# A change to a kernel

A Trainium2 kernel in raw Bass. Each change is traced through the code before it is run; then its result is given, and at the end why.

## The inputs

From the reference program:

~~~python
D_MODEL = 1024
BATCH = 1
SEQ = 512
DEPTH = 2
N_MIXERS = 2
MIX_WIDTH = D_MODEL
X_WIDTH = D_MODEL // 4
N_X_HEADS = 4
X_HEAD_DIM = X_WIDTH // N_X_HEADS
SEQ_MIX_WIDTH = MIX_WIDTH - X_WIDTH
LIN_HEAD_DIM = 128
N_LIN_HEADS = SEQ_MIX_WIDTH // LIN_HEAD_DIM
CONV_WIDTH = 4
CHUNK = 64
SB_HEAD_DIM = 64
N_SB_HEADS = SEQ_MIX_WIDTH // SB_HEAD_DIM
SB_BLOCK = 128
N_MEM = 256
D_FF = 4 * D_MODEL
EPS = 1e-6
N_A_LAYERS = (DEPTH + 1) // 2
N_B_LAYERS = DEPTH // 2
IN_A = 4 * SEQ_MIX_WIDTH + 2 * N_LIN_HEADS + X_WIDTH
IN_B = 3 * SEQ_MIX_WIDTH + X_WIDTH
DEPTH_2 = 1
HG_HEADS = 8
HG_DK = 128
HG_DV = D_MODEL // HG_HEADS
HG_KW = HG_HEADS * HG_DK
HG_VW = HG_HEADS * HG_DV
HG_CHUNK = 32
CONV_WIDTH_2 = D_MODEL
CONV_K = 31
IN_SIZES = (HG_KW, HG_KW, HG_VW, HG_VW, CONV_WIDTH_2, CONV_WIDTH_2, D_MODEL, D_MODEL)
IN_SPLITS = tuple(int(s) for s in np.cumsum(IN_SIZES)[:-1])
N_IN = sum(IN_SIZES)
PEER_HEADS = 8
PEER_NKEYS = 128
PEER_EXPERTS = PEER_NKEYS * PEER_NKEYS
def setup_inputs(seed=0):
    out = dict(first_inputs(seed))
    for name, value in second_inputs(seed + 1).items():
        if name != "x":
            out[name + "_2"] = value
    return out
def setup_inputs(seed=0):
    import zlib
    import numpy as np
    out = dict(_drawn_inputs(seed))
    spreads = {}
    factors = {'mem_norm': 3.521,
     'dt_bias_a': 8.0,
     'ada_b_2': 7.698,
     'norm1_g_2': 8.0,
     'lb_logits_2': 3.765,
     'hg_norm_g_2': 8.0,
     'conv_b_2': 64.0,
     'conv_ln_g_2': 64.0,
     'conv_ln_b_2': 64.0,
     'norm2_g_2': 40.023,
     'final_g_2': 7.812}
    for name, (base, spread) in spreads.items():
        noise = np.random.default_rng([zlib.crc32(name.encode()), seed]).standard_normal(out[name].shape)
        drawn = base * np.exp(spread * noise) if base else spread * noise
        out[name] = jnp.asarray(drawn.astype(out[name].dtype))
    for name, factor in factors.items():
        out[name] = (out[name] * factor).astype(out[name].dtype)
    return out
~~~

## The kernel

This version passes the check below. Parts that the changes do not touch are left out, as marked.

~~~python
from contextlib import ExitStack
import concourse.bass as bass
from concourse import mybir
F32 = mybir.dt.float32
F32R = mybir.dt.float32r
U32 = mybir.dt.uint32
ALU = mybir.AluOpType
ACT = mybir.ActivationFunctionType
AX_X = mybir.AxisListType.X
P = 128
SEQ = 512
D = 1024
DT = D // P
TT = SEQ // P
# ... lines 15 to 19 left out
MW = D - XW
MT = MW // P
# ... lines 22 to 24 left out
SD = 64
CONV_A = 4
NMEM = 256
FF = 4 * D
# ... lines 29 to 35 left out
TOPK = 16
# ... lines 37 to 39 left out
UNIT_N = 256
QUARTERS = 4
QT = FF // P // QUARTERS
HALVES = 4
# ... lines 44 to 66 left out
        self.sem, self.n, self.bank, self.use = sem, n, bank, use
class Unit:
    def __init__(self, u, src, cols, slot, load, before):
        self.u, self.src, self.cols = u, src, cols
        self.slot, self.load, self.before = slot, load, before
        self.then, self.split, self.own, self.high, self.space = None, None, None, None, None
def build(nc, a, out):
    ctx = ExitStack()
    with ctx:
        def sb(name, shape, dt=F32):
            return ctx.enter_context(nc.sbuf_tensor(name, shape, dt))
        def sem(name):
            return ctx.enter_context(nc.semaphore(name))
# ... lines 80 to 88 left out
        with nc.sbuf_tensor("split_arena", [P, ARENA], F32R) as split_arena:
            pass
        arena = sb("arena", [P, ARENA])
# ... lines 92 to 122 left out
        def region(off, tiles, width=SEQ):
            return arena[:, off:off + tiles * width].rearrange("p (t n) -> p t n", n=width)
        landed = [sem(f"weights_landed{i}") for i in range(RING)]
        half_done = sem("half_unit_done")
        row_done = sem("row_summed")
        psum_full = sem("psum_full")
# ... lines 129 to 138 left out
        units = []
        def aux(bank):
            count["aux"] += 1
            uses[bank] += 1
            return Tile(psum_full, count["aux"], bank, uses[bank])
        slot_units = [[] for _ in range(RING)]
        def unit(src, cols=UNIT_N, slot=None):
            slot = len(units) % RING if slot is None else slot
            held = slot_units[slot]
            u = Unit(len(units), src, cols, slot, len(held) + 1, held[-1] if held else None)
            held.append(u)
            units.append(u)
            return u
        def half_tile(u, half, bank):
            uses[bank] += 1
            return Tile(half_done, 2 * u.u + half + 1, bank, uses[bank])
# ... lines 155 to 166 left out
        def close_ada():
            first = ada_tiles[-1].end if ada_tiles else 0
            t = half_tile(ada_units[-1], 1, 5)
            t.first, t.end = first, 2 * len(ada_units)
            ada_tiles.append(t)
        def column_units(w, first, n, ada=False):
            us = []
            for j in range(n):
                us.append(unit(w[first // UNIT_N + j]))
# ... lines 176 to 210 left out
        def plan_mlp(l):
            m = {"norm": aux(4), "first": len(units)}
            up, down = [a[w][4 * QUARTERS * l:4 * QUARTERS * (l + 1)] for w in ("w_up", "w_down")]
            for q in range(QUARTERS):
# ... lines 215 to 218 left out
                if q == 0:
                    m["units"], m["up_tiles"], m["down_tiles"] = uu + du, ut, dt
# ... lines 221 to 294 left out
        out_units, out_tiles, post = [], [], []
        def plan_out(w):
            u, t = column_units(w, 0, D // UNIT_N)
            out_units.append(u)
# ... lines 299 to 302 left out
        mlps = [plan_mlp(0)]
# ... lines 304 to 306 left out
        for first in [3 * MW] + [UNIT_N * j for j in range(3 * MW // UNIT_N)]:
            attn_all.append(unit(a["w_in_b"][first // UNIT_N]))
# ... lines 309 to 311 left out
        ub, sq_units, sv_units = attn_all[0], attn_all[1:1 + 2 * MW // UNIT_N], attn_all[1 + 2 * MW // UNIT_N:]
# ... lines 313 to 315 left out
        sq_tiles = []
# ... lines 317 to 324 left out
        for j, u in enumerate(sq_units):
            for h in range(2):
                sq_tiles.append(half_tile(u, h, (2 * j + h) % 4))
                plan_beside(1, 2 * j + h)
        sv_tiles = []
        for j, u in enumerate(sv_units):
            for h in range(2):
                sv_tiles.append(half_tile(u, h, SV_BANKS[2 * j + h]))
            if j == 0:
                plan_beside(1, 2 * len(sq_units))
        close_ada()
        attn_units = [ub] + sq_units
# ... lines 337 to 349 stand in the diff
                stick[h - 1]["out"] = aux(7 if h < SH else 6)
            elif h and h % 2 == 0:
                stick[h - 2]["out"] = stick[h - 1]["out"] = aux(6 + (h // 2 - 1) % 2)
        plan_out(a["w_out"][D // UNIT_N:])
        mlps.append(plan_mlp(1))
        norms.append(aux(4))
        w2 = a["w_in_2"]
        Z_Q, Z_F, Z_I, Z_G, Z_CA, Z_CB, Z_GA, Z_GB = [D * i for i in range(8)]
        glu_units, glu_tiles = [], []
        for j in range(D // UNIT_N):
            for first, b in ((Z_CA, 0), (Z_CB, 2)):
                u = unit(w2[first // UNIT_N + j])
# ... lines 362 to 398 left out
        def held_unit(j, place, load):
            u = Unit(len(units), wq[j], UNIT_N, None, load, None)
            u.space = place
            units.append(u)
            return u
        def same_unit(u):
            v = Unit(len(units), None, u.cols, u.slot, u.load, None)
            v.space = u.space
            units.append(v)
# ... lines 408 to 422 left out
        first_tiles.append([half_tile(first_units[0], h, h) for h in range(2)])
# ... lines 424 to 436 left out
        def first(u):
# ... lines 438 to 441 left out
        first(reload_unit(5, 0, rest_units[0]))
        rest(2)
        first(reload_unit(6, 1, rest_units[1]))
        first(held_unit(7, 0, 2))
# ... lines 446 to 475 left out
        q_f = region(0, LH)
        k_f = region(LH * SEQ, LH)
        v_f = region(2 * LH * SEQ, LH)
        gate_f = region(3 * LH * SEQ, LH)
        intra_f = region(4 * LH * SEQ, LH)
        kdec_f = region(5 * LH * SEQ, LH)
        memq_f = region(6 * LH * SEQ, XT)
# ... lines 483 to 487 left out
        spare = region(A_SMALL + 2 * SEQ, 8)
# ... lines 489 to 493 left out
        prob_of = [x.rearrange("p a (b m) -> p (a b) m", m=NMEM) for x in (gate_f[:, 0:2, :], region(6 * LH * SEQ - 2 * SEQ, 2))]
        prob_t_of = [gate_f[:, 2:4, :], region(A_SMALL, 2)]
        l2_sq = [sqb[:, 0, :], sqb[:, 1, :], Y[:, 6, :]]
        l2_rstd = [rstd[:, 0, :], rstd[:, 1, :], Y[:, 7, :]]
        qkv = [region(0, 3 * LH)[:, i, :] for i in range(3 * LH)]
# ... lines 499 to 508 left out
        M_HID = 2 * HALVES * 1024
        hid_hi, hid_lo = [split_region(M_HID + i * QT * SEQ, QT) for i in range(2)]
        in_hi, in_lo = [split_region(M_HID + (2 * QT + i * DT) * SEQ, DT) for i in range(2)]
        branch_sq = [region(M_HID, DT), region(M_HID + DT * SEQ, DT)]
        SPARE = [M_HID + (QT - 2) * SEQ, M_HID + (2 * QT - 2) * SEQ]
        def shifted_w(first, spare, turn=0):
            def w(n):
                i = n - first
# ... lines 517 to 520 left out
        mlp_w = [shifted_w(m["units"][0].split, SPARE) for m in mlps]
        def later_w(l):
            return lambda n: weight_pair((n - mlps[l]["units"][0].split - 1) % HALVES)
# ... lines 524 to 526 left out
        MIX_ORDER = list(range(MT, DT)) + list(range(MT))
        mixed_in = each(H)[0:MT] + each(memq_f)
        low_in = each(split_H)[0:MT] + cross_lo
        high_in = [each(split_region(4 * LH * SEQ, DT)), each(split_region(A_SMALL + 2 * SEQ, DT))]
        def column_w(n):
            at = (A_SMALL + 2 * SEQ, A_SMALL + 6 * SEQ, 4 * LH * SEQ + DT * SEQ)[n % 3]
            return split_arena[:, at:at + 1024], split_arena[:, at + 1024:at + 2048]
        def branch_w(n):
            n -= out_units[1][0].split
            hi, lo = ((6 * LH * SEQ - 1024, A_SMALL), (M_HID, M_HID + 1024), (M_HID + 2048, M_HID + 3072))[n % 3]
            return split_arena[:, hi:hi + 1024], split_arena[:, lo:lo + 1024]
        branch_ws = [column_w, branch_w]
        sq_f = region(M_HID, MT)
        sk_f = region(M_HID + MT * SEQ, MT)
        sv_tok = arena[:, M_HID + 2 * MT * SEQ:M_HID + (2 * MT + LH) * SEQ].rearrange("p (t w) -> p t w", w=MW)
# ... lines 542 to 547 stand in the diff
        attn_last = (arena[:, A_SMALL + 7 * SEQ:A_SMALL + 8 * SEQ], rstd[:, 1, 0:3 * P], sqb[:, 1, 0:2 * P],
                     sqb[:, 1, 2 * P:3 * P])
        attn_of = [[attn_f[:, TT * i + j, j * P:] for j in range(TT)] for i in range(2)] + [attn_last]
        below = [[Y[:, TT + 2 * i + j, :] for j in range(2)] for i in range(2)]
        memq_of = [memq_f, memq_f]
        mem_f = region(LH * SEQ, DT, NMEM)
        mem_n = region(2 * LH * SEQ, DT, NMEM)
        mod_part = [x.rearrange("p (b n) -> p b n", n=UNIT_N) for x in (Y[:, 5, :], sqb[:, 0, :])]
        PAD = CONV_B - 1
        glu = arena[:, 0:DT * (SEQ + PAD)].rearrange("p (t n) -> p t n", n=SEQ + PAD)
        A2 = DT * (SEQ + PAD)
        hq_f, yb_f, hb_f, hv_f = [region(A2 + i * DT * SEQ, DT) for i in range(4)]
        hk_f = zga_f = region(0, DT)
        F2 = A2 + 4 * DT * SEQ
        hs_f = region(F2, 8)
# ... lines 563 to 587 left out
        pq_f = region(0, HP)
# ... lines 589 to 653 left out
        in_high = sem("input_high_ready")
# ... lines 655 to 679 left out
        h_pairs = sem("level_pair_ready")
        h_tail = sem("chunk_decay_ready")
        h_kd = sem("decayed_key_ready")
        h_qd = sem("hgrn_query_ready")
        merged = sem("merged_ready")
        spilled = [sem(f"gate_tile_stored{i}") for i in range(SPILL)]
        zgb_back = sem("branch_gate_landed")
        zg_back = sem("output_gate_landed")
        zga_back = sem("mixer_gate_landed")
        key_ready = sem("hgrn_key_ready")
        s_keys = sem("keys_landed")
        held_landed = [sem(f"held_query_landed{i}") for i in range(3)]
# ... lines 692 to 697 stand in the diff
        soft_out = sem("gate_exp_ready")
        row_landed = [sem(f"row_landed{i}") for i in range(len(row_slots))]
        diag_ready = sem("diagonals_ready")
        dot_ready = sem("row_dot_ready")
        gelu_ready = sem("row_gelu_ready")
        gate_norm = sem("gates_normalized")
        gates_act = sem("gate_logs_ready")
        tok_exp = sem("token_decay_ready")
        def full(eng, t):
            eng.wait_ge(t.sem, t.n)
        def have(eng, t):
            eng.wait_ge(bank_out[t.bank], t.use)
        def stick_score(t, j):
            return psum[t.bank][:, j * P:] if j < TT - 1 else psum[t.bank][:, 0:P]
# ... lines 712 to 735 left out
        def blk(ap, n):
            return ap[:, n * P:(n + 1) * P]
# ... lines 738 to 758 left out
        def _(sp):
            sp.dma_start(mem_f, a["mem"]).then_inc(s_mem, 16)
            def load(u):
                if u.before and u.before.split is not None:
                    sp.wait_ge(split_ready, u.before.split + 2)
                elif u.before:
                    sp.wait_ge(half_done, 2 * (u.before.u + 1))
                sp.dma_start(ring[:, u.slot, 0:u.src.shape[1]], u.src).then_inc(landed[u.slot], 16)
            def load_mlp(l):
                up, down = [a[w][4 * QUARTERS * l:4 * QUARTERS * (l + 1)] for w in ("w_up", "w_down")]
                with sp.Fori(0, QUARTERS) as i:
                    for j, u in enumerate(mlps[l]["units"]):
                        src = up[bass.ds(i * 4 + j, 1)] if j < 4 else down[bass.ds(i * 4 + (j - 4), 1)]
                        sp.wait_ge(half_done, i * 16 + 2 * (u.before.u + 1))
                        sp.dma_start(ring[:, u.slot, :], src.rearrange("o p n -> p (o n)")).then_inc(landed[u.slot], 16)
            load(units[0])
            for i, s_ in enumerate(s_x):
                sp.dma_start(X[:, 4 * i:4 * i + 4, :], a["x"][:, 4 * i:4 * i + 4, :]).then_inc(s_, 16)
# ... lines 777 to 783 stand in the diff
                load(u)
            sp.wait_ge(half_done, 2 * (wide_units[-1].u + 1))
            for s_ in spilled:
                sp.wait_ge(s_, 16 * (3 * DT // SPILL))
            sp.dma_start(yb_f, gates_dram[0:DT].rearrange("k p n -> p k n")).then_inc(zgb_back, 16)
            sp.dma_start(H[:, :, :], gates_dram[2 * DT:3 * DT].rearrange("k p n -> p k n")).then_inc(zg_back, 16)
            for h in range(HH):
                sp.wait_ge(h_kd, h + 1)
                sp.dma_start(zga_f[:, h, :], gates_dram[DT + h]).then_inc(zga_back, 16)
                if h % 2:
                    load(ya_units[h // 2])
            sp.wait_ge(mix_ready, LH + HH)
            for i, keys in enumerate(keys_t):
                sp.dma_start(keys, a["peer_keys_2"][:, PH * P * i:PH * P * (i + 1)]).then_inc(s_keys, 16)
            for u in wo_units:
                load(u)
            for u in first_units[0:2]:
                load(u)
            sp.wait_ge(half_done, 2 * (wo_units[-1].u + 1))
            sp.dma_start(y_flat[:, D:3 * D], first_units[2].src).then_inc(held_landed[0], 16)
            sp.dma_start(pq_f[:, PH:, P:P + UNIT_N], first_units[3].src.rearrange("p (k n) -> p k n", n=UNIT_N)).then_inc(
                held_landed[1], 16)
            sp.dma_start(y_flat[:, 3 * D:4 * D], first_units[4].src[:, 0:D]).then_inc(held_landed[2], 16)
            sp.dma_start(x_tok, first_units[4].src[:, D:2 * D]).then_inc(held_landed[2], 16)
            for u in first_units[FIRST:PH - 1]:
                load(u)
            sp.wait_ge(half_done, 2 * (rest_units[2].u + 1))
            sp.dma_start(y_flat[:, D:3 * D], first_units[PH - 1].src).then_inc(held_landed[0], 16)
            for n in range(TT):
                for x in range(2):
                    sp.wait_ge(out_ready, 2 * n + x + 1)
                    sp.dma_start(out[0, n * P:(n + 1) * P, 512 * x:512 * (x + 1)], h_tok[:, n, 512 * x:512 * (x + 1)]).then_inc(
                        stored, 16)
            sp.wait_ge(stored, 32 * TT)
        @block.gpsimd
        def _(pool):
# ... lines 820 to 842 left out
            def scale_modulation(u):
                pool.wait_ge(landed[u.slot], 16 * u.load)
# ... lines 845 to 876 left out
            for l in range(DEPTH):
                if l:
                    done = [2 * u.u + h + 1 for u in attn_units for h in range(2)]
                    for i, (u, h) in enumerate((u, h) for u in attn_units for h in range(2)):
                        place = (half_done, done[i - HALVES] if i >= HALVES else 2 * attn_units[0].u + i + 1 - HALVES)
                        waits = [(landed[u.slot], 16 * u.load), place]
# ... lines 883 to 885 left out
                for u in out_units[l]:
                    for h in range(2):
                        low_half(u, h, branch_ws[l])
                for i, (u, h) in enumerate((u, h) for u in mlps[l]["units"] for h in range(2)):
# ... lines 890 to 893 left out
                    else:
                        split_half(u, h, mlp_w[l], ((landed[u.slot], 16 * u.load),
                                                    (half_done, 2 * u.u + h + 1 - (HALVES + 1 if i <= 2 * HALVES else HALVES))),
                                   u.own + h + 1)
                with pool.Fori(0, QUARTERS - 1) as i:
                    for u in mlps[l]["second"]:
                        for h in range(2):
                            split_half(u, h, later_w(l), ((landed[u.slot], i * 32 + 16 * u.load),
                                                     (half_done, i * 16 + 2 * u.u + h + 1 - HALVES)),
                                       i * 16 + u.own + h + 1)
            for i, (u, h) in enumerate((u, h) for u in wide_units for h in range(2)):
                back = QT if i < 4 else i - 3 if i < WIDE_FOUR + 2 else i - 1
                waits = [(landed[u.slot], 16 * u.load), (half_done, 2 * wide_units[0].u + (back if i >= 4 else -back))]
# ... lines 907 to 909 left out
            pool.wait_ge(half_done, 2 * (wide_units[-1].u + 1))
            for h in range(HH):
                pool.wait_ge(cum_ready, h + 1)
                for lv in range(LEVELS):
                    half = 1 << lv
                    b = hb_f[:, h, :].rearrange("p (n w) -> p n w", w=2 * half)
                    dif = h_dif[:, lv % 2, :].rearrange("p (n w) -> p n w", w=2 * half)
# ... lines 917 to 919 left out
                    mid = b[:, :, half - 1:half].to_broadcast([P, SEQ // (2 * half), half])
                    pool.tensor_tensor(dif[:, :, 0:half], mid, b[:, :, 0:half], ALU.subtract)
                    pool.tensor_tensor(dif[:, :, half:], b[:, :, half:], mid, ALU.subtract).then_inc(h_sub, 1)
# ... lines 923 to 935 left out
            for i, (u, h) in enumerate(((u, h) for u in ya_units[2:] + wo_units for h in range(2)), 4):
                t = hg[HH - 1]["o"]
                place = ((bank_out[t.bank], t.use) if i < OUT_SLOTS else
                         (half_done, 2 * ya_units[0].u + i + 1 - (4 if 8 <= i < 10 else OUT_SLOTS)))
                split_half(u, h, out_w, ((landed[u.slot], 16 * u.load), place), u.own + h + 1)
            for r in range(NROW):
# ... lines 942 to 949 left out
                elif slot_of[r] >= 8:
                    pool.wait_ge(half_done, 2 * (rest_units[rest_order[-1]].u + 1))
# ... lines 952 to 955 left out
        def _(pe):
# ... lines 957 to 985 left out
            def query_landed(u):
                pe.wait_ge(landed[u.slot] if u.space is None else held_landed[u.space], 16 * u.load)
            def project(us, tiles, rhs, width=SEQ, ready=None):
                for j, u in enumerate(us):
                    pe.wait_ge(landed[u.slot], 16 * u.load)
# ... lines 991 to 993 left out
            def product(u, h, t, rhs, width=SEQ, ready=None):
# ... lines 995 to 999 left out
                m.then_inc(half_done, 1)
            def modulation(u):
# ... lines 1002 to 1004 left out
                c = 2 * u.ada - t.first
# ... lines 1006 to 1008 left out
                for h in range(2):
                    pe.matmul(psum[t.bank][:, c + h:c + h + 1], mod_part[u.layer][:, u.ada % 2, h * P:(h + 1) * P], ones[:, 0:1],
                              start=True, stop=True).then_inc(half_done, 1)
# ... lines 1012 to 1014 left out
            def turn(t, parts):
                free(pe, t)
                at = 0
                for src in parts:
                    r, c = src.shape
                    m = pe.transpose(psum[t.bank][0:c, at:at + r], src, ident[0:r, 0:r])
                    at += r
                m.then_inc(psum_full, 1)
            def cross_scores(l, x):
                r = slice((x % 2) * XD, (x % 2) * XD + XD)
# ... lines 1025 to 1058 left out
            def split_steps(n, w, t, a_hi, a_lo, k, first, last):
                hi, lo = [x.rearrange("p (k n) -> p k n", n=P)[:, k, :] for x in w(n)]
                pe.matmul(psum[t.bank][:], hi, a_hi[k], start=first, stop=False)
                pe.matmul(psum[t.bank][:], lo, a_hi[k], start=False, stop=False)
                return pe.matmul(psum[t.bank][:], hi, a_lo[k], start=False, stop=last)
            def split_product(u, h, w, t, a_hi, a_lo, ready=None, order=range(DT)):
                for i, k in enumerate(order):
# ... lines 1066 to 1068 left out
                m.then_inc(half_done, 1)
            def split_first(us, w, tiles, a_hi, a_lo, ready, order=range(DT), part=slice(0, DT)):
                for i, k in list(enumerate(order))[part]:
                    ready(i)
                    for j, t in enumerate(tiles):
# ... lines 1074 to 1079 left out
                        if i == DT - 1:
                            m.then_inc(half_done, 1)
            def split_out(l):
                us, tiles, w = out_units[l], out_tiles[l], branch_ws[l]
# ... lines 1084 to 1095 left out
            def mlp(l):
                m = mlps[l]
                keep_clock(m["up_tiles"][0])
                split_first(m["units"], mlp_w[l], m["up_tiles"][0:HALVES], each(in_hi), each(in_lo),
                            lambda k: pe.wait_ge(in_split, IN_MLP[l] + k + 1))
                total_sum(m["norm"], Y)
                def quarter(i, first, w):
# ... lines 1103 to 1105 left out
                    for n in range(first, 8):
                        u, h, t = m["units"][n // 2], n % 2, m["up_tiles"][n]
                        begin(u, h, t)
                        split_product(u, h, w, t, each(in_hi), each(in_lo))
                    u = m["units"][4]
                    for k in range(DT):
                        pe.wait_ge(up_ready, i * QT + (FT * l + k + 1))
                        for h, t in enumerate(m["down_tiles"][0:2]):
# ... lines 1114 to 1116 left out
                            if k == DT - 1:
                                x.then_inc(half_done, 1)
                    for n in range(2, 8):
                        u, h, t = m["units"][4 + n // 2], n % 2, m["down_tiles"][n]
# ... lines 1121 to 1123 left out
                with pe.Fori(1, QUARTERS) as i:
# ... lines 1125 to 1130 left out
            def memory_values(l, between=None):
                uv = kv_units[l][1]
                pe.wait_ge(landed[uv.slot], 16 * uv.load)
                for n in range(2):
# ... lines 1135 to 1141 left out
                    m.then_inc(half_done, 1)
# ... lines 1143 to 1148 left out
            pe.wait_ge(landed[head_unit.slot], 16 * head_unit.load)
# ... lines 1150 to 1153 left out
            m.then_inc(half_done, 2)
# ... lines 1155 to 1166 left out
            for i, t in enumerate(qkv_tiles):
# ... lines 1168 to 1177 left out
                if i == 1:
                    pe.wait_ge(beta_ready, 1)
                    pe.wait_ge(gates_ready, 1)
                    turn(head_turn, [blk(head_rows[0:HC], n) for n in range(TT)])
# ... lines 1182 to 1188 left out
            for g, d in enumerate(delta):
                heads = range(g * GH, (g + 1) * GH)
                for j, h in enumerate(heads):
# ... lines 1192 to 1197 left out
                    for t, rhs in ((kk, k_f), (qk, q_f)):
                        free(pe, t)
                        for n in range(TT):
                            m = pe.matmul(blk(psum[t.bank], n), blk(k_f[:, h, :], n), blk(rhs[:, h, :], n), start=True,
# ... lines 1202 to 1206 left out
                for lv in range(LEVELS):
                    for j in range(GH):
# ... lines 1209 to 1211 left out
                        for n in range(TT):
                            m = pe.matmul(blk(psum[t.bank], n), blk(B_t[j], n), blk(T_t[j], n) if lv else ident[:],
# ... lines 1214 to 1217 left out
                    for j in range(GH):
# ... lines 1219 to 1223 left out
                        if lv < LEVELS - 1:
                            tx = d["TX"][lv][j]
                            for n in range(TT):
                                m = pe.matmul(blk(psum[tx.bank], n), blk(U_t[j], n), blk(X_t[j], n), start=True, stop=True)
                            m.then_inc(psum_full, 1)
                        for n in range(TT):
                            m = pe.matmul(blk(psum[t.bank], n), blk(X_t[j], n), blk(U_t[j], n), start=True, stop=True)
                        m.then_inc(psum_full, 1)
                for j, h in enumerate(heads):
                    turn(d["kturn"][j], [blk(k_f[:, h, :], n) for n in range(TT)])
                    turn(d["vturn"][j], [blk(v_f[:, h, :], n) for n in range(TT)])
                for j, h in enumerate(heads):
# ... lines 1236 to 1239 left out
                    for n in range(TT):
                        m = pe.matmul(blk(psum[t.bank], n), blk(U_t[j], n), blk(L_t[j], n), start=True, stop=True)
# ... lines 1242 to 1245 left out
                    for n in range(TT):
                        m = pe.matmul(blk(psum[t.bank], n), blk(B_t[j], n), blk(U_t[j], n), start=True, stop=True)
# ... lines 1248 to 1251 left out
            for n, st in enumerate(scan):
                for g in range(2):
                    if n:
# ... lines 1255 to 1257 left out
                        for j in range(GH):
                            h = g * GH + j
                            m = pe.matmul(blk(psum[t.bank], j), blk(k_f[:, h, :], n), state[:, h, :], start=True, stop=True)
                        m.then_inc(psum_full, 1)
                for g in range(2):
# ... lines 1263 to 1266 left out
                    for j in range(GH):
                        h = g * GH + j
                        if n:
                            pe.matmul(blk(psum[t.bank], j), state[:, h, :], blk(q_f[:, h, :], n), start=True, stop=False)
                        m = pe.matmul(blk(psum[t.bank], j), blk(v_f[:, h, :], n), blk(intra_f[:, h, :], n), start=n == 0,
                                      stop=True)
                    m.then_inc(psum_full, 1)
                    if n < TT - 1:
                        t = st["sd"][g]
                        free(pe, t)
                        for j in range(GH):
                            h = g * GH + j
                            m = pe.matmul(blk(psum[t.bank], j), blk(kdec_f[:, h, :], n), blk(v_f[:, h, :], n), start=True,
# ... lines 1280 to 1285 left out
            split_first([ub], attn_w, memq_tiles[1] + sq_tiles[0:1], each(split_Y), each(attn_lo),
                        lambda k: pe.wait_ge(in_split, IN_ATTN + k + 1))
            total_sum(norms[2], H)
            def token_factors():
                free(pe, factor_turn)
                for n in range(TT):
                    m = pe.matmul(psum[factor_turn.bank][:, n:n + 1], blk(rstd[0:1, 0, :], n), ones[0:1, 0:1], start=True,
                                  stop=True)
                m.then_inc(psum_full, 1)
            for i, t in enumerate(sq_tiles[1:], 1):
                j, h = divmod(i, 2)
                u = sq_units[j]
                pe.wait_ge(split_ready, u.split + h + 1)
                free(pe, t)
                split_product(u, h, attn_w, t, each(split_Y), each(attn_lo))
                if i == 1:
                    for t in memq_tiles[1]:
                        have(pe, t)
                    token_factors()
                if h:
                    modulation(attn_all[j].then)
# ... lines 1307 to 1318 stand in the diff
                if j == len(sv_units) - 1:
                    for t in sq_tiles:
                        have(pe, t)
                    stick_scores(0)
                pe.wait_ge(landed[u.slot], 16 * u.load)
                for h in range(2):
                    t = sv_tiles[2 * j + h]
                    free(pe, t)
                    for n in range(2):
                        for k in range(DT):
                            m = pe.matmul(psum[t.bank][:, n * UNIT_N:(n + 1) * UNIT_N], blk(H[:, k, :], 2 * h + n),
                                          block_of(u, k, 0, UNIT_N), start=k == 0, stop=k == DT - 1)
                    m.then_inc(half_done, 1)
                modulation(attn_all[len(sq_units) + j].then)
                for what, x in beside(len(sq_tiles) + j - 1) if j < 2 else ():
# ... lines 1334 to 1338 left out
            def stick_sums(h):
                sp_h, below_h = soft_f[:, TT * (h % 2):TT * (h % 2) + TT, :], below[h % 2]
                pe.wait_ge(below_ready, h + 1)
                for j in STICK_ORDER:
                    t = stick[h]["sum"][j]
                    if j < TT - 1:
                        free(pe, t)
                    m = pe.matmul(stick_score(t, j), neg_tri[:], sp_h[:, j, j * P:], start=False, stop=j == TT - 1,
# ... lines 1347 to 1352 left out
            def stick_out(heads):
                t = stick[heads[0]]["out"]
                free(pe, t)
                pe.wait_ge(attn_ready, TT * (heads[-1] + 1))
                for j in range(TT):
                    for h in heads:
                        r = slice((h % 2) * SD, (h % 2) * SD + SD)
                        m = pe.matmul(psum[t.bank][r, j * P:], sv_tok[:, j, h * SD:(h + 1) * SD], attn_of[h % 3][j],
# ... lines 1361 to 1395 left out
            def hgrn_kv(h):
# ... lines 1397 to 1400 left out
                for n in range(TT - 1):
                    m = pe.matmul(blk(psum[t.bank], n), blk(h_kdt, n), blk(hv_f[:, h, :], n), start=True, stop=True)
                m.then_inc(psum_full, 1)
            def hgrn_out(h):
# ... lines 1405 to 1409 left out
                for n in range(TT):
                    if n:
                        pe.matmul(blk(psum[t.bank], n), blk(h_state, n - 1), blk(hq_f[:, h, :], n), start=True, stop=False)
                    m = pe.matmul(blk(psum[t.bank], n), blk(hv_f[:, h, :], n), blk(h_score[:, h % 2, :], n), start=n == 0,
# ... lines 1414 to 1423 left out
            for h in range(HH):
                def branch(k):
                    u, t = yb_units[h // 2], yb_tiles[h]
                    if k == 0:
                        pe.wait_ge(landed[u.slot], 16 * u.load)
# ... lines 1429 to 1432 left out
                    if k == DT - 1:
                        m.then_inc(half_done, 1)
                t = hg[h]["diag"]
                free(pe, t)
                for n in range(TT):
                    m = pe.matmul(blk(psum[t.bank], n), blk(hk_f[:, h, :], n), blk(hq_f[:, h, :], n), start=True, stop=True)
# ... lines 1439 to 1441 left out
                for lv in range(LEVELS):
# ... lines 1443 to 1446 left out
                    for n in range(TT):
                        p = blk(h_pair[:, lv % 2, :], n)
                        m = pe.matmul(blk(psum[t.bank], n), p, p, start=True, stop=True)
# ... lines 1450 to 1456 left out
                turn(hg[h]["kturn"], [blk(h_kdec, n) for n in range(TT)])
                turn(hg[h]["vturn"], [blk(hv_f[:, h, :], n) for n in range(TT)])
# ... lines 1459 to 1463 left out
            mixer_first(ya_tiles[0:1], slice(0, HH - 3))
            hgrn_out(HH - 1)
            mixer_first([None, ya_tiles[1]], slice(0, HH - 5))
            head_sum(HH - 1)
            mixer_first([None, ya_tiles[1]], slice(HH - 5, HH - 3))
            mixer_first(ya_tiles[0:2], slice(HH - 3, HH))
# ... lines 1470 to 1483 left out
            for i, (t, cols) in enumerate(zip(last_norm, (slice(0, P), slice(P, SEQ)))):
# ... lines 1485 to 1490 left out
            def key_scores(n, g):
# ... lines 1492 to 1497 left out
                for j in range(2 * heads):
                    m = pe.matmul(blk(psum[t.bank], j), blk(pq_f[:, 2 * head + j, :], n), blk(keys_t[(2 * head + j) // PH], (2 * head + j) % PH),
# ... lines 1500 to 1513 left out
            def query_piece(j, y):
# ... lines 1515 to 1524 left out
                if part:
                    m.then_inc(half_done, 1)
            def first_half(j, h):
# ... lines 1528 to 1531 left out
                for k in range(DT):
                    m = pe.matmul(blk(psum[t.bank], h), block_of(u, k, h * P), H[:, k, 0:P], start=k == 0, stop=k == DT - 1)
                m.then_inc(half_done, 1)
            def first_head():
                u = first_units[0]
                pe.wait_ge(landed[u.slot], 16 * u.load)
                for t in first_tiles[0]:
                    free(pe, t)
                for k in range(DT):
                    normed(k)
                    for h, t in enumerate(first_tiles[0]):
                        m = pe.matmul(blk(psum[t.bank], 0), block_of(u, k, h * P), H[:, k, 0:P], start=k == 0, stop=k == DT - 1)
                        if k == DT - 1:
                            m.then_inc(half_done, 1)
            def token_turn(n, x):
                turn(tok_turns[n][x], [blk(H[:, 4 * x + j, :], n) for j in range(4)])
# ... lines 1548 to 1557 left out
            for i in range(NGRP):
# ... lines 1559 to 1567 left out
                if i == gain_at:
                    for x, t in enumerate(gain_turns):
                        free(pe, t)
                        for j in range(4):
                            k = 4 * (x % 2) + j
                            col = ada[:, 5, k:k + 1] if x < 2 else vcol("final_g_2", k)
                            m = pe.matmul(blk(psum[t.bank], j), col.to_broadcast([P, P]), ident[:], start=True, stop=True)
# ... lines 1575 to 1580 left out
        def _(act):
# ... lines 1582 to 1604 left out
            def head_scale(tiles, base, src, scale, ready=None, tail=None):
# ... lines 1606 to 1614 left out
                for i in range(len(tiles)):
                    if ready:
                        ready(i)
                    act.activation(sqb[:, i % 2, :], src[:, i, :], ACT.Square).then_inc(hs_ready, 1)
# ... lines 1619 to 1626 left out
            def take(t, dst, func=ACT.Copy, width=SEQ, rows=slice(0, P)):
                full(act, t)
                act.activation(dst, psum[t.bank][rows, 0:width], func).then_inc(bank_out[t.bank], 1)
# ... lines 1630 to 1646 left out
            def high_half(u, h, w):
                hi, _ = [x.rearrange("p (k n) -> p k n", n=P) for x in w(u.split + h)]
                act.wait_ge(landed[u.slot], 16 * u.load)
# ... lines 1650 to 1667 left out
            def mlp(l):
# ... lines 1669 to 1677 left out
                act.wait_ge(half_done, 2 * m["units"][0].u + 1)
                high_half(m["units"][2], 1, mlp_w[l])
                norm_factor(m["norm"])
                with act.Fori(0, QUARTERS) as i:
                    for j, t in enumerate(m["up_tiles"]):
                        act.wait_ge(bank_out[t.bank], i * 2 + t.use)
                        act.activation(sqb[:, j % 2, :], sqb[:, j % 2, :], ACT.Square).then_inc(hid_square, 1)
                        act.wait_ge(hid_square, i * QT + (FT * l + j + 1))
                        act.activation(hid_hi[:, j, :], sqb[:, j % 2, :], ACT.Copy).then_inc(hid_high, 1)
                def added(eng, k):
                    t = m["down_tiles"][k]
                    eng.wait_ge(bank_out[t.bank], t.use + 2 * (QUARTERS - 1))
# ... lines 1690 to 1968 left out
            act.wait_ge(half_done, 2 * (yb_units[-1].u + 1))
# ... lines 1970 to 1981 left out
            first, others = slice(0, P), slice(P, SEQ)
            for k in range(DT):
# ... lines 1984 to 1986 left out
                else:
                    act.wait_ge(block_ready, 1)
                    act.activation(H[:, k, first], X[:, k, first], ACT.Square).then_inc(sq_ready, 1)
# ... lines 1990 to 2097 left out
        def _(dve):
# ... lines 2099 to 2101 left out
            def take(t, dst, width=SEQ, rows=slice(0, P)):
                full(dve, t)
                dve.tensor_copy(dst, psum[t.bank][rows, 0:width]).then_inc(bank_out[t.bank], 1)
# ... lines 2105 to 2137 left out
            def sum_modulation(u):
                if u.layer:
                    dve.wait_ge(landed[u.slot], 16 * u.load)
                    dve.tensor_tensor(raw(u), raw(u), bc_last(c_col[:], UNIT_N), ALU.mult).then_inc(mod_scaled, 1)
                dve.wait_ge(mod_scaled, u.ada + 1)
                if u.ada >= 2:
                    dve.wait_ge(half_done, 2 * (ada_units[u.ada - 2].u + 1))
                dve.tensor_reduce(mod_part[u.layer][:, u.ada % 2, :], raw(u).rearrange("p k n -> p n k"), AX_X,
                                  ALU.add).then_inc(mod_sum, 1)
            def keep_modulation(layer):
                t = ada_tiles[layer]
                full(dve, t)
                dve.tensor_tensor(ada[:].rearrange("p a k -> p (a k)")[:, t.first:t.end], psum[t.bank][:, 0:t.end - t.first],
                                  vec[:, voff["ada_b_2"] + t.first:voff["ada_b_2"] + t.end], ALU.add).then_inc(
# ... lines 2152 to 2170 left out
            def mlp(l):
# ... lines 2172 to 2174 left out
                def quarter(i, first, last):
                    for j in range(QT + 1):
                        if j < QT:
                            t = m["up_tiles"][j]
                            dve.wait_ge(t.sem, i * 16 + t.n)
                            if j >= 2:
                                dve.wait_ge(up_ready, i * QT + (FT * l + j - 1))
                            dve.scalar_tensor_tensor(sqb[:, j % 2, :], psum[t.bank][:], 0.0, rstd[:, 0, :], ALU.max,
                                                     ALU.mult).then_inc(bank_out[t.bank], 1)
                        if j:
                            dve.wait_ge(hid_high, i * QT + (FT * l + j))
# ... lines 2186 to 2392 left out
            def softplus(h):
                for j, t in enumerate(stick[h]["z"]):
# ... lines 2395 to 2397 left out
                    dst = soft_f[:, TT * (h % 2) + j, j * P:]
# ... lines 2399 to 2413 left out
            def take_scaled(t, dst, s=1.0):
                full(dve, t)
                dve.scalar_tensor_tensor(dst, psum[t.bank][:], s, rstd[:, 0, :], ALU.mult, ALU.mult).then_inc(
                    bank_out[t.bank], 1)
            def take_query(i):
                dst, s = (sq_f[:, i, :], SD ** -0.5) if i < MT else (sk_f[:, i - MT, :], 1.0)
# ... lines 2420 to 2567 left out
            for h in range(HH):
# ... lines 2569 to 2576 left out
                def pairs(lv):
                    half = 1 << lv
# ... lines 2579 to 2587 left out
                    dve.tensor_tensor(v[0][:, :, half:], v[3][:, :, half:], v[1][:, :, half:], ALU.mult).then_inc(h_pairs, 1)
# ... lines 2589 to 2632 left out
            first, others = slice(0, P), slice(P, SEQ)
            for k, t in enumerate(wo_tiles):
                full(dve, t)
                for cols in (slice(0, SEQ),) if k < DT - 1 else (first, others):
                    m = dve.scalar_tensor_tensor(X[:, k, cols], psum[t.bank][:, cols], ada[:, 2, k:k + 1], X[:, k, cols], ALU.mult,
                                                 ALU.add)
                    m.then_inc(block_ready if cols == first else bank_out[t.bank], 1)
# ... lines 2640 to 2667 left out
            def first_ids():
                half = TOPK // 2
# ... lines 2670 to 2693 left out
                dve.tensor_copy(experts[0][:, 0:half], e_first[:, 0:half]).then_inc(first_ready, 1)
# ... lines 2695 to 2824 left out
~~~

## The check

Each version is built for the chip and then run in the instruction-level simulator with its race detector on. The run must end, and the outputs must be finite and agree with the reference within bounds. A version can fail by a data race, a semaphore race, a deadlock, NaN or inf, wrong values, a read of memory that it has not written, or a refusal by the build. The simulator fills memory that was never written with NaN and refuses most reads of bytes that still belong to an earlier tile.

## Change 1, to the kernel above

~~~diff
--- before.py
+++ after.py
@@ -337,13 +337,13 @@
         split_units(attn_units)
         stick = []
         STICK_ORDER = (0, 1, 3, 2)
-        def score_tiles(h):
-            t = {j: aux(3 * (h % 2) + (0, 1, 2, 1)[j]) for j in STICK_ORDER}
+        def score_tiles(h, order=STICK_ORDER):
+            t = {j: aux(3 * (h % 2) + (0, 1, 2, 1)[j]) for j in order}
             return [t[j] for j in range(TT)]
-        stick.append({"z": score_tiles(0)})
+        stick.append({"z": score_tiles(0, range(TT))})
         for h in range(SH + 1):
             if h + 1 < SH:
-                stick.append({"z": score_tiles(h + 1)})
+                stick.append({"z": score_tiles(h + 1, range(TT))})
             if h < SH:
                 stick[h]["sum"] = score_tiles(h)
             if h >= SH - 1:
@@ -542,6 +542,8 @@
         def attn_w(n):
             return weight_pair((n - attn_units[0].split - 1) % HALVES)
         attn_lo = in_lo
+        first_x = region(M_HID + (2 * QT + DT + 1) * SEQ, 4)
+        sq_x, sk_x = [[first_x[:, i, :], first_x[:, 2 + i, :]] + [x[:, p, :] for p in range(MT - 2)] for i, x in enumerate((sq_f, sk_f))]
         soft_f = region(0, 2 * TT)
         attn_f = region(2 * TT * SEQ, 2 * TT)
         stick_tmp = Y[:, 0:TT, :]
@@ -692,6 +694,7 @@
         block_ready = sem("first_block_ready")
         scaled_ready = sem("query_input_scaled")
         id_ready = sem("expert_ids_ready")
+        rows_swapped = [sem(f"stick_rows_swapped{i}") for i in range(2)]
         first_ready = sem("first_expert_ids_ready")
         first_gates = sem("first_gates_ready")
         soft_in = sem("gate_logits_ready")
@@ -777,7 +780,25 @@
             for u in units[1:mlps[0]["first"]]:
                 load(u)
             load_mlp(0)
-            for u in units[mlps[0]["first"] + 8 * QUARTERS:mlps[1]["first"]]:
+            for u in units[mlps[0]["first"] + 8 * QUARTERS:out_units[1][0].u]:
+                load(u)
+            def swap_rows(p):
+                if p < 2:
+                    sp.wait_ge(half_done, 2 * (sq_units[-1].u + 1))
+                    for i in (p, MT + p):
+                        have(sp, sq_tiles[i])
+                else:
+                    full(sp, stick[2 * p - 3]["z"][TT - 1])
+                for src, dst in ((sq_f, sq_x), (sk_f, sk_x)):
+                    for a, b in ((0, SD), (SD, 0)):
+                        sp.dma_start(dst[p][b:b + SD], src[a:a + SD, p, :]).then_inc(rows_swapped[p % 2], 16)
+            for p in range(2):
+                swap_rows(p)
+            for u in out_units[1]:
+                load(u)
+            for p in range(2, MT):
+                swap_rows(p)
+            for u in units[out_units[1][-1].u + 1:mlps[1]["first"]]:
                 load(u)
             load_mlp(1)
             for u in units[mlps[1]["first"] + 8 * QUARTERS:ya_units[0].u]:
@@ -1307,12 +1328,17 @@
                 for what, x in beside(i - 1):
                     cross_step(1, what, x)
             def stick_scores(h):
-                r = slice((h % 2) * SD, (h % 2) * SD + SD)
-                for j in STICK_ORDER:
+                if h % 2 == 0:
+                    pe.wait_ge(rows_swapped[h // 2 % 2], 64 * (h // 4 + 1))
+                tile = h // 2
+                for j in range(TT):
                     t = stick[h]["z"][j]
                     if j < TT - 1:
                         free(pe, t)
-                    pe.matmul(stick_score(t, j), blk(sk_f[r, h // 2, :], j), sq_f[r, h // 2, j * P:], start=j < TT - 1,
+                    half = (h + j) % 2
+                    r = slice(half * SD, half * SD + SD)
+                    keys, queries = (sk_x[tile], sq_x[tile]) if j % 2 else (sk_f[:, tile, :], sq_f[:, tile, :])
+                    pe.matmul(stick_score(t, j), blk(keys[r, :], j), queries[r, j * P:], start=j < TT - 1,
                               stop=True, skip_group_check=True).then_inc(psum_full, 1)
             pe.wait_ge(norm_out, 3 * DT)
             for j, u in enumerate(sv_units):
~~~

### Trace

1. The diff, hunk by hunk.
 - `score_tiles` gains `order`. The z tiles take `range(TT)`; the sum tiles keep (0,1,3,2). This touches `psum_full` numbers and banks 0-5.
 - `first_x`, `sq_x`, `sk_x`: new names over arena bytes.
 - `rows_swapped[0..1]`: two new semaphores.
 - SP: unit loads are cut at `out_units[1]`; `swap_rows(p)` issues four DMAs for each of 6 tiles.
 - PE: `stick_scores` waits on `rows_swapped`, walks j = 0..3, and takes odd j from the swapped copy.

2. Constants. MW = 768, MT = 6, LH = 6, TT = 4, SH = 12, QT = 8, DT = 8, HALVES = 4, M_HID = 8192. `sq_f` is 8192..11264, `sk_f` 11264..14336, `sv_tok` 14336..17408. `in_lo` is 8192 + 24*512 = 20480..24576. `first_x` starts at 8192 + 25*512 = 20992 and ends at 23040, so it is `in_lo` tiles 1..4. The build already allocates that range, and the views are F32 on both sides of the DMA, so there is no cast.

3. Does a swap overwrite `attn_lo` while PE reads it? For p < 2 SP runs `sp.wait_ge(half_done, 2 * (sq_units[-1].u + 1))`, which follows the last `split_product` reading `attn_lo`. The sv products read H and the ring. Closed by that wait.

4. Who wrote the sources? For p = 0 SP waits `have` on `sq_tiles[0]` and `sq_tiles[6]`; for p = 1, on 1 and 7. `take_query` maps i < 6 to `sq_f[i]` and i >= 6 to `sk_f[i-6]`, so these are the right pairs. For p >= 2 no `have` stands in SP, but `full(sp, stick[2p-3]["z"][3])` follows PE's `for t in sq_tiles: have(pe, t)`. All sources are ordered.

5. Values. `dst[64:128] = src[0:64]` and `dst[0:64] = src[64:128]`. Head 0, j = 0: half 0 of the original. Head 0, j = 1: half 1 of the copy, which holds head 0. Head 5, j = 2: half 1 of the original tile 2. Head 11, j = 3: half 0 of `sq_x[5]`, holding old rows 64..127, which is head 11. The operands match. The loop name `a` is local to `swap_rows`, so `load_mlp`'s `a` is untouched.

6. Copies in place. `sq_x[2..5]` are `sq_f[0..3]`, and likewise for keys.
 - p = 2 writes `sq_f[0]` after head 1's z[3]. With order 0..3 that is head 1's last score, so heads 0 and 1 have finished reading.
 - p = 3 writes `sq_f[1]` after head 3.
 - p = 4 writes `sq_f[2]` after head 5, and the p = 2 DMA also read `sq_f[2]`. Head 4 waited for `rows_swapped[0] >= 128`, so that DMA has landed.
 - p = 5 writes `sq_f[3]` after head 7, and the p = 3 DMA landed before head 6.
 - p = 2 over p = 0's source: head 0 waited for 64, so that read is complete.
 No WAR hazard remains here.

7. Semaphore counts. Each swap gives 4*16 = 64. Thresholds: h=0 sem0 64, h=2 sem1 64, h=4 sem0 128, h=6 sem1 128, h=8 sem0 192, h=10 sem1 192. The Trainium skill's DMA page warns that DMAs in flight sharing a semaphore can meet a partial threshold. Here the wait is for the full sum of all four, and p+2 is issued only after the head that waited for p. No later wave can fill the count early.

8. Deadlock at head 0? PE waits in `stick_scores(0)` before the last sv product. SP must first load every unit below `out_units[1][0].u`. The ring depth follows from `landed` advancing by 32 per quarter of 8 units: 2 loads per slot, so 4 slots. The last unit before the out units replaces one four places earlier, whose product precedes head 0. Then the swaps wait only for sq products and takes. An out-unit load would wait for the last sv product, which lies behind head 0; the diff puts the p = 0, 1 swaps ahead of those loads. Closed.

9. Deadlock at head 4? SP issues four `out_units[1]` loads before p = 2. With four slots each replaces a unit that is not an out unit, so none waits for a branch split. Those units are the sv and modulation ones, done before the later heads. p = 2 then waits for head 1 only, and PE needs it at head 4. `load_mlp(1)` follows p = 5, which needs head 7 only. No cycle.

10. `first_x` against later tenants. `high_in[1]` starts at `A_SMALL + 2 * SEQ`. The definition of `A_SMALL` is left out; if `memq_f` (18432..19456) ends where it begins, that start is 20480 and `first_x` is tiles 1..4 of `high_in[1]`. Tile 0 is untouched by the copies. Tile k would receive the output of heads 2k, 2k+1. Tiles 1 and 2 hold the copy for heads 0, 1; tiles 3 and 4 the one for heads 2, 3. Their new data appears after head 3's, 5's, 7's and 9's output, by which time the scores reading the copies are done. `attn_last` begins at tile 5, exactly where `first_x` ends. The layout fits, though the writing lines are left out.

11. PSUM. z[1] and z[3] share bank 3*(h%2)+1: z[1] covers columns 128.. with start set, z[3] columns 0..127 with start clear. The Trainium skill's PSUM page says a start clears the bank's bits, so z[3] overwrites. z[2] between them is in another bank. Is there a row-tile collision? The PSUM page forbids different row tiles in one bank at the same time. j = 1 and j = 3 both use half (h+1)%2, the same row tile; j = 0 and j = 2 use the other half in banks of their own. Earlier bank users are held off by `free`, and z[3] follows z[1], which waited.

12. Numbering. PE issues z in 0,1,2,3 and `aux` numbers it so; sums stay 0,1,3,2 on both sides. Per-bank use order of z is unchanged (1 then 3). Could the `softplus` waits rest on the old order? Those lines are left out. A wait by tile on z[3] before reading z[1] still works, since z[2] needs only bank 3*(h%2)+2 from an earlier use.

13. Branch weights. `branch_w` n%3 = 1 covers 8192..10240, which is `sq_f[0..3]`, and n%3 = 2 covers 10240..12288. Before, `sq_f[0..3]` fell idle after head 7; now head 11 reads `sq_f[3]` and `sk_f[3]`. The waits in front of those writes are left out. A wait for head 11's last score would cover it only if it names something at or after z[3]; a wait on z[2] would no longer do. No printed line shows a short wait.

14. Weighing. The riskiest new access is the in-place DMA over `sq_f[p-2]`. It is closed by `full(sp, stick[2 * p - 3]["z"][TT - 1])` together with the 64-per-swap wait. Residual risk sits in unprinted waits for the branch weights and `softplus`, where a failure would show first as a data race. The printed lines are consistent, so a pass is forecast.

Verdict before the run: it passes the check (chance of passing: 72 in 100).

### Result

The version passed the check. It also gave the right result on a Trainium2 chip.

## Why change 1 passed

A near version failed with a data race:

~~~text
RaceCondition: Single-core race (core 0)
READ(arena) without proper synchronization with prior op WRITE(split_arena) which is Activation instruction #546, but this READ is only synchronized with Activation instructions through #545.
Prior Instruction I-14895 : ACT Activation wait:S[bank_read6]>=26 out=[dt.float32r@split_arena_set+20480:[[24960, 128], [1, 512]]] in=[dt.float32@normed_set:[[4096, 128], [1, 512]], 0, 1, 0] func=ActivationFunctionType.Copy  update:S[input_high_ready]++1
[cut]
~~~

From that version to this one:

~~~diff
--- before.py
+++ after.py
@@ -543,5 +543,6 @@
             return weight_pair((n - attn_units[0].split - 1) % HALVES)
         attn_lo = in_lo
-        sq_x, sk_x = region(M_HID + (2 * QT + DT) * SEQ, 2), region(M_HID + (2 * QT + DT + 2) * SEQ, 2)
+        first_x = region(M_HID + (2 * QT + DT + 1) * SEQ, 4)
+        sq_x, sk_x = [[first_x[:, i, :], first_x[:, 2 + i, :]] + [x[:, p, :] for p in range(MT - 2)] for i, x in enumerate((sq_f, sk_f))]
         soft_f = region(0, 2 * TT)
         attn_f = region(2 * TT * SEQ, 2 * TT)
@@ -791,5 +792,5 @@
                 for src, dst in ((sq_f, sq_x), (sk_f, sk_x)):
                     for a, b in ((0, SD), (SD, 0)):
-                        sp.dma_start(dst[b:b + SD, p % 2, :], src[a:a + SD, p, :]).then_inc(rows_swapped[p % 2], 16)
+                        sp.dma_start(dst[p][b:b + SD], src[a:a + SD, p, :]).then_inc(rows_swapped[p % 2], 16)
             for p in range(2):
                 swap_rows(p)
@@ -1330,4 +1331,5 @@
                 if h % 2 == 0:
                     pe.wait_ge(rows_swapped[h // 2 % 2], 64 * (h // 4 + 1))
+                tile = h // 2
                 for j in range(TT):
                     t = stick[h]["z"][j]
@@ -1336,5 +1338,5 @@
                     half = (h + j) % 2
                     r = slice(half * SD, half * SD + SD)
-                    keys, queries = (sk_x[:, h // 2 % 2, :], sq_x[:, h // 2 % 2, :]) if j % 2 else (sk_f[:, h // 2, :], sq_f[:, h // 2, :])
+                    keys, queries = (sk_x[tile], sq_x[tile]) if j % 2 else (sk_f[:, tile, :], sq_f[:, tile, :])
                     pe.matmul(stick_score(t, j), blk(keys[r, :], j), queries[r, j * P:], start=j < TT - 1,
                               stop=True, skip_group_check=True).then_inc(psum_full, 1)
~~~

The riskiest point is where the swapped rows live. In the near version all six tiles used `region(M_HID + (2 * QT + DT) * SEQ, 2)` and the two tiles after it, 20480 to 22528, and `p % 2` reused them up to head 11. The message shows an ACT Copy writing `split_arena_set+20480` for 512 elements and raising `input_high_ready`. That is exactly `sq_x[:, 0, :]`, the query copy for p = 0, 2 and 4. The checker found an `arena` read not ordered after that write. The reader is not named; it is likely a PE score matmul of a later even tile.

In this version `first_x` starts one tile higher, at 20992, and holds only the copies for heads 0 to 3. From p = 2 on, the copies go into `sq_f[p - 2]` and `sk_f[p - 2]`, which `full(sp, stick[2 * p - 3]["z"][TT - 1])` proves idle: with scores issued in order 0 to 3, z[3] is that head's last. PE waits for 64 per swap before reading. The branch input can therefore fill 20480 onward while later heads still score. The deciding rule is the checker's ordering rule in the message, applied to overlaps in the code. The chip run also gave the right result.

The trace in hindsight. The forecast was right. Step 10 decided it together with step 6: `first_x` leaves tile 0 at 20480 alone and serves only heads 0 to 3, and the later copies overwrite tiles whose scores are finished. Recounted: `first_x` is 20992 to 23040, the thresholds are 64, 128 and 192, and p = 2 to 5 wait on heads 1, 3, 5 and 7. Step 10 inferred `A_SMALL` from left-out lines; the message confirms a high-half write at 20480. Step 8 rested partly on unprinted unit order, and steps 12 and 13 left the `softplus` and branch-weight waits open. The pass settles those for the checker on this program.

To carry over. When a change parks copies in borrowed arena bytes, list the next writer of each tile and the last head that still reads the copy. For an in-place reuse, check that the wait names something at or after the last read in the new issue order.
